# A change to a kernel

A Trainium2 kernel in raw Bass. Each change is traced through the code before it is run; then its result is given, and at the end why.

## The inputs

From the reference program:

~~~python
D_MODEL = 2048
BATCH = 1
SEQ = 256
DEPTH = 1
CHUNK = 64
HEAD_DIM = 128
N_MIX_HEADS = D_MODEL // HEAD_DIM
SB_HEADS = N_MIX_HEADS // 2
RET_HEADS = N_MIX_HEADS - SB_HEADS
SB_WIDTH = SB_HEADS * HEAD_DIM
RET_WIDTH = RET_HEADS * HEAD_DIM
MIX_WIDTH = SB_WIDTH + RET_WIDTH
IN_WIDTH = 3 * SB_WIDTH + 4 * RET_WIDTH
Q_BLOCK = 128
ROPE_THETA = 10000.0
PEER_HEADS = 8
PEER_KEYS = 128
PEER_EXPERTS = PEER_KEYS * PEER_KEYS
PEER_KEY_DIM = 256
PEER_HALF = PEER_KEY_DIM // 2
PEER_TOPK = 16
PEER_TOKEN_BLOCK = 128
LN_EPS = 1e-5
NORM_EPS = 1e-6
DEEPNORM_ALPHA = (2.0 * DEPTH) ** 0.25
DEEPNORM_BETA = (8.0 * DEPTH) ** -0.25
kernel_name = 'hybrid_sb_retention_peer_block'
_drawn_inputs = setup_inputs
def setup_inputs(seed: int = 0) -> dict:
    key = jax.random.key(seed)
    ks = jax.random.split(key, 14)
    f32 = jnp.float32
    def nrm(k, shape, scale):
        return scale * jax.random.normal(k, shape, f32)
    return {
        'x': jax.random.normal(ks[0], (BATCH, SEQ, D_MODEL), f32),
        'w_in': nrm(ks[1], (DEPTH, D_MODEL, IN_WIDTH), D_MODEL ** -0.5),
        'sb_norm_w': 1.0 + nrm(ks[2], (DEPTH, SB_WIDTH), 0.02),
        'ret_norm_w': 1.0 + nrm(ks[3], (DEPTH, RET_WIDTH), 0.02),
        'w_out': nrm(ks[4], (DEPTH, MIX_WIDTH, D_MODEL), DEEPNORM_BETA * MIX_WIDTH ** -0.5),
        'ln1_w': 1.0 + nrm(ks[5], (DEPTH, D_MODEL), 0.02),
        'ln1_b': nrm(ks[6], (DEPTH, D_MODEL), 0.02),
        'w_pq': nrm(ks[7], (DEPTH, D_MODEL, PEER_HEADS * PEER_KEY_DIM), D_MODEL ** -0.5),
        'sub_keys': nrm(ks[8], (DEPTH, PEER_HEADS, 2, PEER_KEYS, PEER_HALF), PEER_HALF ** -0.5),
        'expert_u': nrm(ks[9], (DEPTH, PEER_EXPERTS, D_MODEL), D_MODEL ** -0.5),
        'expert_v': nrm(ks[10], (DEPTH, PEER_EXPERTS, D_MODEL), DEEPNORM_BETA),
        'ln2_w': 1.0 + nrm(ks[11], (DEPTH, D_MODEL), 0.02),
        'ln2_b': nrm(ks[12], (DEPTH, D_MODEL), 0.02),
    }
def setup_inputs(seed=0):
    import zlib
    import numpy as np
    out = dict(_drawn_inputs(seed))
    spreads = {}
    factors = {'ret_norm_w': 3.145, 'ln2_w': 8.46, 'ln2_b': 8.457, 'sb_norm_w': 2.842}
    for name, (base, spread) in spreads.items():
        noise = np.random.default_rng([zlib.crc32(name.encode()), seed]).standard_normal(out[name].shape)
        drawn = base * np.exp(spread * noise) if base else spread * noise
        out[name] = __import__('jax').numpy.asarray(drawn.astype(out[name].dtype))
    for name, factor in factors.items():
        out[name] = (out[name] * factor).astype(out[name].dtype)
    return out
~~~

## The kernel

This version passes the check below. Parts that the changes do not touch are left out, as marked.

~~~python
from contextlib import ExitStack
import numpy as np
import concourse.bass as bass
from concourse import mybir
P = 128
SEQ, D = 256, 2048
TB = SEQ // P
KT = D // P
HD = 128
SBH, RTH = 8, 8
INW = 3 * SBH * HD + 4 * RTH * HD
CHUNK = 64
PH, PKEYS, TOPK = 8, 128, 16
SETS = 2 * PH
EXPERTS = PKEYS * PKEYS
NT = EXPERTS // P
COLS = 512
# ... lines 18 to 27 left out
RAWS, SPLITS = 4, 4
PAIRS = NT // 2
PAIRS_A = 18
# ... lines 31 to 35 left out
ROUND = TB * TOPK
GATE_SLOTS = 3
ZEROS = 24
PACKED = TOPK // 2
# ... lines 40 to 50 stand in the diff
APPLIED_AHEAD = 48
AT_MIX0, AT_MIX1, AT_X1 = 24, 11, 3
HALF = KT // 2
HELD = 4
HELD_AT = NT - HELD
END_LOADS = 40
SHIFTS, RSTDS = 0, 4
ROWS = 4
DMA1, DMA4 = 16, 16
X1_OUT = 16 * TB * 2 * ROWS
# ... lines 61 to 63 left out
KEY_BANK = (0, 1, 6, 7)
AT_Q, AT_SCORE, AT_Q_OUT = 3, 6, 8
Q_RANK = Q_PQ + KT + 8
SCORED = (11, 12, 27, 28, 43, 44)
# ... lines 68 to 74 stand in the diff
    with ctx:
        base = 16640
        def at(name, shape, dt, offset):
            return nc.alloc_sbuf_tensor_at(name, [P, *shape], dt, offset=offset)
        A_HI, A_LO = base, base + 16384
        RAW, SPL = base + 32768, base + 49152
        KEEP = base + 65536
        W0 = KEEP + 15872
        act_both = at("act_both", [KT, 2, SEQ], f32r, A_HI)
        act_hi, act_lo = act_both[:, :, 0, :], act_both[:, :, 1, :]
        raw = at("raw", [RAWS, 2, COLS], f32, RAW)
        split_hi = at("split_hi", [SPLITS, COLS], f32r, SPL)
        split_lo = at("split_lo", [SPLITS, COLS], f32r, SPL + 8192)
        small = at("small", [2, P], f32, KEEP)
        places = at("places", [TB, P], u32, KEEP + 1024)
        stats = at("stats", [256], f32, KEEP + 4096)
        moments = at("moments", [TB, RTH, 2], f32, W0 + 127616)
        soft_a = at("soft_a", [2, 384], f32, KEEP + 5120)
        pick_n = at("pick_n", [3, TB, P], f32, KEEP + 5120)
        gates = [at(f"gates{i}", [2, DENSE], f32, KEEP + (1024, 2560, 13312)[i]) for i in range(GATE_SLOTS)]
        picked = at("picked", [3, HB], u32, KEEP + 14848)
# ... lines 96 to 102 stand in the diff
        v_hi = at("v_hi", [UNITS, UNIT], f32r, SPL)
        v_tiles = [at(f"v_tile{i}", [UNIT], f32, W0 + 98304 + 4096 * i if i < AHEAD else RAW + 4096 * (i - AHEAD))
                   for i in range(RING)]
        v_lo = [at(f"v_lo{i}", [UNIT], f32r, W0 + 98304 + 4096 * i if i < AHEAD else RAW + 4096 * (i - AHEAD))
# ... lines 107 to 111 left out
        cst = at("cst", [4608], f32, W0 + 90112)
# ... lines 113 to 130 left out
        T0 = W0 + 114688
# ... lines 132 to 147 left out
        low_moved = at("low_moved", [4, COLS], f32, A_HI + 8192)
        ln2w = at("ln2w", [D], f32, W0)
        ln2b = at("ln2b", [D], f32, W0 + 8192)
# ... lines 151 to 163 stand in the diff
        cos_t = cst[:, 0:256].rearrange("p (b d) -> p b d", b=TB)
        sin_t = cst[:, 256:512].rearrange("p (b d) -> p b d", b=TB)
        decay = cst[:, 512:3584].rearrange("p (h q) -> p h q", h=RTH)
        tri = cst[:, 3584:3712]
# ... lines 168 to 170 left out
        def sem(name):
            return ctx.enter_context(nc.semaphore(name))
# ... lines 173 to 180 left out
        score_free = sem("score_free")
        gelu_done = sem("gelu_done")
        half_out = sem("half_out")
        x_in = [sem(f"x_in{i}") for i in range(4)]
        small_in, tab_in, keys_in, ln1_in, ln2_in = (sem(n) for n in ("small_in", "tab_in", "keys_in", "ln1_in", "ln2_in"))
        norms_in, x1_out, x1_in, y_stored = (sem(n) for n in ("norms_in", "x1_out", "x1_in", "y_stored"))
# ... lines 187 to 211 left out
        values_ready = sem("values_ready")
        act_out = [sem(f"act_out{i}") for i in range(4)]
# ... lines 214 to 219 stand in the diff
        row_used, half_moved, own_summed = sem("row_used"), sem("half_moved"), sem("own_summed")
        low_ready, low_out, low_added, own_rows = (
# ... lines 222 to 227 left out
        MEAN, VAR, RSTD, NHALF, SHIFT, BN, TOKEN, PLACE = 0, 16, 48, 80, 112, 160, 240, 242
        class Chain:
            def __init__(self, eng, s):
                self.eng, self.sem, self.n = eng, s, 0
            def step(self, instruction):
                self.n += 1
                instruction.then_inc(self.sem, 1)
                self.eng.wait_ge(self.sem, self.n)
            def add(self, instruction):
                self.n += 1
                instruction.then_inc(self.sem, 1)
# ... lines 239 to 244 stand in the diff
            return ap[:, n % 2, n // 2 * 1024:n // 2 * 1024 + 1024]
        def fill_place(f):
# ... lines 247 to 257 left out
        def _(sp):
            def dense(view, first_q, g, wait, col=None, between=None):
                for kk in range(KT // 2):
                    if between:
                        between(kk)
                    if wait or kk >= RAWS:
                        sp.wait_ge(lo_ready, g * KT + first_q + 2 * kk + 2 - 2 * RAWS)
# ... lines 265 to 270 left out
            def out_pair(pair, between):
                for n in range(4 * HALF // 2):
                    between(n)
                    kind, g, k = n // HALF, n % HALF // (HALF // 2), n % (HALF // 2)
# ... lines 275 to 290 left out
            def u_pair(i):
                for k in range(RAWS):
                    sp.wait_ge(lo_ready, raw_free_at(k, i - 1))
                    u_half(i, k)
# ... lines 295 to 337 left out
            def store_x1(b):
                def between(kk):
                    h, r = kk // ROWS, kk % ROWS
                    part = slice(h * 1024 + r * 256, h * 1024 + r * 256 + 256)
                    sp.dma_start(x1_dram[:, b, part], x1_cols[:, b, part]).then_inc(x1_out, 16)
                return between
            for g in range(1, G_PQ):
                by_rows(g, True, store_x1(g - 1) if g <= TB else None)
# ... lines 346 to 355 stand in the diff
            with sp.Fori(PREFETCH + AHEAD, PAIRS) as i:
                u_pair(i)
            for k in range(RAWS):
                sp.wait_ge(lo_ready, raw_free_at(k, PAIRS - 1))
# ... lines 360 to 365 left out
            sp.dma_start(ln2w[:, :], ln2_w.partition_broadcast(P)).then_inc(ln2_in, 16)
            v_pairs(END_LOADS, END_LOADS + 3)
            sp.dma_start(ln2b[:, :], ln2_b.partition_broadcast(P)).then_inc(ln2_in, 16)
            v_pairs(END_LOADS + 3, END_LOADS + 6)
            sp.wait_ge(x1_out, X1_OUT)
            sp.dma_start(x1_back[:, FULL, :], x1_dram[:, FULL, :]).then_inc(x1_in, 16)
            v_pairs(END_LOADS + 6, END_LOADS + 9)
            sp.dma_start(x1_back[HB:P, PART, :], x1_dram[0:HB, PART, :]).then_inc(x1_in, 16)
            sp.dma_start(x1_back[0:HB, PART, :], x1_dram[HB:P, PART, :]).then_inc(x1_in, 16)
            v_pairs(END_LOADS + 9, PAIRS)
            sp.wait_ge(row_used, STEPS)
            sp.dma_start(row_half[0:HB, :], row_sum[HB:P, :]).then_inc(half_moved, 16)
# ... lines 378 to 381 left out
            for b, q, ready, count in ((PART, 0, y_ready, 1), (PART, 1, y_ready, 2), (PART, 2, y_last, 1),
# ... lines 383 to 385 left out
                part = y_out[:, b, q * COLS:(q + 1) * COLS]
# ... lines 387 to 393 left out
        def _(pe):
# ... lines 395 to 573 left out
            def turn_q(j):
# ... lines 575 to 578 left out
                for i in range(4):
                    col = (n * 4 + i) * P
                    last = nc.tensor.transpose(ps[:, 4 + b, i * P:(i + 1) * P], q_nat[:, b, col:col + P], ident)
                last.then_inc(turned, 1)
            def score(j):
# ... lines 584 to 587 left out
                for i in range(4):
                    last = nc.tensor.matmul(ps[:, 6 + b, i * P:(i + 1) * P], q_t[:, n * 4 + i, b * P:(b + 1) * P],
                                            keys_t[:, n * 4 + i, :], start=True, stop=True)
                last.then_inc(sc_ready, 1)
# ... lines 592 to 606 left out
                        score(j)
            def score_pair(pair, after=None, parity=0):
# ... lines 609 to 621 stand in the diff
                        pe.wait_ge(score_free, pair * 2 + (t - 1))
                    for q in two:
                        pe.wait_ge(hi_ready, pair * 8 + (Q_U + q + 1))
                        for i in range(3 if q % 4 == 3 else 4):
                            wide(first + t, q, i)
                    for q in two:
                        pe.wait_ge(lo_ready, pair * 8 + (Q_U + q + 1))
                        for i in range(4):
                            last = narrow(first + t, q, i)
                        if q % 4 == 3:
                            last = wide(first + t, q, 3)
                        last.then_inc(split_free, 1)
# ... lines 634 to 647 left out
            def value_tile(j, t, first=False):
                pe.wait_ge(w_lo, j + 1)
                for unit in range(2):
                    hi, lo = v_hi[:, (2 * t + unit) % UNITS, :], v_lo[(2 * t + unit) % RING]
                    pe.wait_ge(v_lo_ready, j * 2 + (unit + 1))
                    for q in (2 * unit, 2 * unit + 1):
                        if first:
                            pe.wait_ge(score_free, NT + q - 1)
                        cols = slice(q % 2 * COLS, q % 2 * COLS + COLS)
                        for b in range(TB):
                            last = value_product(wsplit[:, t % 4, :], q, hi[:, cols], lo[:, cols], b, first, False)
# ... lines 659 to 680 left out
        def _(act):
# ... lines 682 to 862 left out
            def split_u(pair, q):
# ... lines 864 to 866 left out
                nc.scalar.activation(split_hi[:, q % SPLITS, :], raw[:, q // 2, q % 2, :], ACT.Copy).then_inc(hi_ready, 1)
            def second_half_out(pair, t, parity):
                bank = 2 * parity + t
# ... lines 870 to 880 stand in the diff
                n = pair * 2 + t
# ... lines 882 to 888 stand in the diff
                    if after is not None:
                        after(q)
                    if q == 6 and not (isinstance(pair, int) and pair == 0):
                        gelu(pair, -2, 2 - 2 * parity)
                    if q == 7 and not (isinstance(pair, int) and pair == 0):
                        store_act(pair, -2, 2 - 2 * parity)
                second_half_out(pair, 0, parity)
                if kept is not None:
                    keep_set(*kept)
                if staged_set is not None:
                    stage_set(*staged_set)
                for q in range(4):
                    split_u(pair + 1, q)
                    if q == 2 and not (isinstance(pair, int) and pair == 0):
                        gelu(pair, -1, 3 - 2 * parity)
                    if q == 3 and not (isinstance(pair, int) and pair == 0):
                        store_act(pair, -1, 3 - 2 * parity)
                second_half_out(pair, 1, parity)
            act.wait_ge(x1_out, X1_OUT)
# ... lines 908 to 933 left out
            with act.Fori(PAIRS_A // 2 - 3, PAIRS_A // 2 - 1) as i:
                for s in range(2):
                    u_pair(i * 2 + s, s)
            u_pair(PAIRS_A - 2, 0)
            u_pair(PAIRS_A - 1, 1)
# ... lines 939 to 944 stand in the diff
                if q == 6:
                    gelu(PAIRS - 1, -2, 0)
                if q == 7:
                    store_act(PAIRS - 1, -2, 0)
            second_half_out(PAIRS - 1, 0, 1)
            def split_w(pair):
                slot, j = pair % 2 * 2, 2 * pair
                act.wait_ge(applied, pair + 1)
                if pair == 1:
                    for bank in range(4):
                        act.wait_ge(act_out[bank], 16 + 8 * PAIRS)
                    act.wait_ge(score_free, NT + 2)
# ... lines 957 to 961 left out
            def split_v(unit):
                if unit < UNITS:
                    act.wait_ge(split_free, Q_V + SPLITS - 2 * (1 - unit % 2))
# ... lines 965 to 967 left out
                nc.scalar.activation(v_hi[:, unit % UNITS, :], v_tiles[unit % RING][:, :], ACT.Copy).then_inc(v_hi_ready, 1)
# ... lines 969 to 1020 left out
        def _(dve):
# ... lines 1022 to 1203 left out
            def to_columns(n, c0, c1):
                blk, cols = n % 2, slice(n // 2 * 1024, n // 2 * 1024 + 1024)
                dve.wait_ge(v_chain, chain.n)
                some = slice(P * c0, P * c1)
# ... lines 1208 to 1242 left out
            def split_u(pair, q):
                dve.wait_ge(hi_ready, pair * 8 + (Q_U + q + 1))
                vec.tensor_tensor(split_lo[:, q % SPLITS, :], raw[:, q // 2 % RAWS, q % 2, :],
                                  split_hi[:, q % SPLITS, :].bitcast(f32), ALU.subtract).then_inc(lo_ready, 1)
# ... lines 1247 to 1253 stand in the diff
                    add_halves(pair, -1, 3 - 2 * parity)
                split_u(pair, 2 * k + 1)
# ... lines 1256 to 1258 left out
                def add(self, instruction):
                    self.n += 1
                    instruction.then_inc(v_chain, 1)
                    return self.n
# ... lines 1263 to 1268 left out
            dve.sem_inc(score_free, 2)
            c0 = chain.n
            def rank_set(lc, h, s, pair=None):
                n = h * 2 + s
                cols = [head_s[:, s, c, :] for c in range(2)]
# ... lines 1274 to 1313 left out
            for s in range(2):
                rank_set(lc, PH // 2, s, s + 1)
            assert lc.n == TOP_STEPS, lc.n
            with dve.Fori(PH // 2 + 1, PH) as i:
                lc = LoopChain(i, c0, TOP_STEPS)
# ... lines 1319 to 1336 stand in the diff
                chain.step(vec.tensor_scalar(pos_i[:, 0, :, :], pos_u[:, :, :], 4, None, ALU.logical_shift_right))
                chain.step(vec.tensor_scalar(pos_i[:, 1, :, :], pos_u[:, :, :], TOPK - 1, None, ALU.bitwise_and))
                chain.step(vec.tensor_copy(ps[:, 6, :],
# ... lines 1340 to 1375 left out
            def softmax_end():
                dve.wait_ge(exp_ready, 1)
                chain.step(vec.tensor_reduce(gsum[:, 0, :], best[:, :, :], AX.X, ALU.add))
                chain.step(vec.reciprocal(gsum[:, 1, :], gsum[:, 0, :]))
                vec.tensor_tensor(pick_n[:, 2, :, :].rearrange("p b (h k) -> p (b h) k", k=TOPK), best[:, :, :],
                                  gsum[:, 1, :].unsqueeze(2).to_broadcast([P, TB * PH, TOPK]), ALU.mult
                                  ).then_inc(topk_done, 1)
# ... lines 1383 to 1389 stand in the diff
                    chain.add(vec.scalar_tensor_tensor(
# ... lines 1391 to 1400 stand in the diff
                vec.tensor_copy(places_u[HB:P, :, :], places_f[HB:P, :, :]).then_inc(places_ready, 1)
                vec.tensor_copy(places[:, :, :], pick_n[:, 1, :, :]).then_inc(topk_done, 1)
            assert SOFT + 1 + TB * PH // 2 == PAIRS_A - 1
# ... lines 1404 to 1406 left out
            dve.wait_ge(lo_ready, Q_U + 8 * PAIRS_A)
            add_halves(PAIRS_A - 1, 0, 2)
            for k in range(2):
# ... lines 1410 to 1417 stand in the diff
            split_two(PAIRS - 1, 1, 2)
            split_two(PAIRS - 1, 1, 3)
            add_halves(PAIRS - 1, 0, 2)
            def split_w(pair):
                slot, j = pair % 2 * 2, 2 * pair
                dve.wait_ge(w_hi, 2 * pair + 2)
                vec.tensor_tensor(wsplit[:, slot:slot + 2, LO0:LO0 + DENSE], wexp[:, j:j + 2, :],
                                  wsplit[:, slot:slot + 2, HI0:HI0 + DENSE].bitcast(f32), ALU.subtract).then_inc(w_lo, 2)
            def split_v(unit):
                dve.wait_ge(v_hi_ready, unit + 1)
                vec.tensor_tensor(v_lo[unit % RING][:, :], v_tiles[unit % RING][:, :],
                                  v_hi[:, unit % UNITS, :].bitcast(f32), ALU.subtract).then_inc(v_lo_ready, 1)
            def add_row(j):
                dve.wait_ge(row_in[j % ROW_SLOTS], 32 * (j // ROW_SLOTS + 1))
                dve.wait_ge(weight_ready, j // W_GROUP + 1)
                row, weight = rows[j % ROW_SLOTS][:, :], picked_w[:, j:j + 1]
                if j == 0:
                    vec.tensor_scalar(row_sum[:, :], row, weight, None, ALU.mult).then_inc(row_used, 1)
                else:
                    dve.wait_ge(row_used, j)
                    vec.scalar_tensor_tensor(out=row_sum[:, :], in0=row, scalar=weight, in1=row_sum[:, :],
                                             op0=ALU.mult, op1=ALU.add).then_inc(row_used, 1)
# ... lines 1440 to 1444 left out
            done = 0
            for pair in range(1, HELD_AT // 2):
                split_w(pair)
                for n in range(4):
                    split_v(4 * pair + n)
                    if (n == 1 or n == 3 and pair % 12 == 8) and pair > FIRST_STEP and done < STEPS:
                        add_row(done)
                        done += 1
            assert done == STEPS, done
            split_w(PAIRS - 2)
            for n in range(2 * HELD):
                half, t, unit = n // HELD, n % HELD, 2 * HELD_AT + n
                dve.wait_ge(v_hi_ready, unit + 1)
                vec.tensor_tensor(v_lo[unit % RING][:, :], v_tiles[unit % RING][:, :],
                                  end_hi[:, t, 2 * half:2 * half + 2, :].bitcast(f32).rearrange("p a c -> p (a c)"),
                                  ALU.subtract).then_inc(v_lo_ready, 1)
# ... lines 1461 to 1484 left out
            def end_norm(b, q):
                acc, cols = ps[:, 4 * b + q, :], slice(q * COLS, (q + 1) * COLS)
# ... lines 1487 to 1506 left out
        def _(pool):
# ... lines 1508 to 1553 left out
            def end_affine(b, q, n):
                pool.wait_ge(last_scaled, SHIFTS + n + 1)
                part, cols = y_out[:, b, q * COLS:(q + 1) * COLS], slice(q * COLS, (q + 1) * COLS)
# ... lines 1557 to 1559 left out
            for n in range(6):
                pool.wait_ge(var_ready, n + 1)
                first, w = ((0, 16), (0, 16), (0, 1), (1, 1), (PART, 1), (FULL, 1))[n]
                eng.tensor_tensor(stats[:, RSTD + first:RSTD + first + w], stats[:, VAR + first:VAR + first + w],
                                  stats[:, NHALF:NHALF + w], ALU.pow).then_inc(rstd_ready, 1)
                if n == 1:
                    pool.wait_ge(norms_in, 32)
                    for b in range(TB):
# ... lines 1568 to 1570 left out
                        cols = slice(INW - RTH * HD, INW)
                        eng.tensor_tensor(proj[:, b, cols], proj[:, b, cols], norm_w[:, SBH * HD:D], ALU.mult
                                          ).then_inc(gate_weighted, 1)
                if n == 3:
                    def split_lo_u(pair, q):
                        pool.wait_ge(hi_ready, pair * 8 + (Q_U + q + 1))
                        eng.tensor_tensor(split_lo[:, q % SPLITS, :], raw[:, q // 2, q % 2, :],
                                          split_hi[:, q % SPLITS, :].bitcast(f32), ALU.subtract).then_inc(lo_ready, 1)
                    pool.wait_ge(lo_ready, Q_RANK)
                    with pool.Fori(Q_RANK // 8, Q_U // 8) as i:
                        for q in range(8):
                            pool.wait_ge(hi_ready, i * 8 + (q + 1))
                            eng.tensor_tensor(split_lo[:, q % SPLITS, :], raw[:, q // 2, q % 2, :],
                                              split_hi[:, q % SPLITS, :].bitcast(f32), ALU.subtract).then_inc(lo_ready, 1)
                    for q in range(8):
                        split_lo_u(0, q)
                    with pool.Fori(1, PAIRS_A) as i:
# ... lines 1588 to 1611 stand in the diff
                                pool.wait_ge(scattered[b], 16 * per_head[b] * h)
# ... lines 1613 to 1618 stand in the diff
                        slot = pair % GATE_SLOTS
                        eng.dma_start(gates[slot][:, :, :], gate_tiles[:, 2 * pair:2 * pair + 2, :]).then_inc(gate_in[slot], 16)
                    def apply_gates(pair):
                        slot = pair % GATE_SLOTS
                        pool.wait_ge(gate_in[slot], 16 * (pair // GATE_SLOTS + 1))
                        pool.wait_ge(gelu_done, pair * 2 + 2)
                        part = wexp[:, 2 * pair:2 * pair + 2, :]
                        eng.tensor_tensor(part, part, gates[slot][:, :, :], ALU.mult).then_inc(applied, 1)
# ... lines 1627 to 1636 left out
                    def load_acts(k):
                        for j in range(k * W_GROUP, (k + 1) * W_GROUP):
                            eng.indirect_dma_start(picked_act[:, j:j + 1], None, act_dram,
                                                   bass.IndirectOffsetOnAxis(ap=picked[:, 2, j:j + 1], axis=0)
                                                   ).then_inc(act_in[k % 2], 16)
# ... lines 1642 to 1649 stand in the diff
                        apply_gates(pair)
                    pool.wait_ge(v_free, 1)
                    for j in range(2):
                        load_row(j)
                    for bank in range(4):
                        pool.wait_ge(act_out[bank], 16 + 8 * PAIRS)
                    for k in range(2):
# ... lines 1657 to 1662 stand in the diff
                        weigh(k)
                        if k + 1 < W_GROUPS:
                            load_acts(k + 1)
                        for j in range(k * W_GROUP + ROW_SLOTS - W_GROUP, k * W_GROUP + ROW_SLOTS):
                            load_row(j)
                            if pair < PAIRS:
                                apply_gates(pair)
# ... lines 1670 to 1672 left out
                    eng.tensor_tensor(row_sum[0:HB, :], row_sum[0:HB, :], row_half[0:HB, :], ALU.add).then_inc(own_summed, 1)
                    pool.wait_ge(x1_in, X1_IN)
                    for q in range(4):
                        part = x1_back[HB:P, PART, q * COLS:(q + 1) * COLS]
                        pool.wait_ge(low_in[q], 16)
                        eng.tensor_tensor(part, part, low_moved[HB:P, q, :], ALU.add).then_inc(low_added, 1)
# ... lines 1679 to 1682 left out
def constant_tables():
# ... lines 1684 to 1691 left out
    seen = (i // CHUNK) >= (j // CHUNK)
# ... lines 1693 to 1697 left out
    cst = np.concatenate([by_block(cos), by_block(sin), decay, (r >= c), np.ones((P, P)), causal,
                          np.where(causal, 0.0, BIG)], -1).astype(np.float32)
    small = np.stack([np.eye(P), np.broadcast_to(np.arange(P), (P, P))], 1).astype(np.float32)
    return np.ascontiguousarray(cst), np.ascontiguousarray(small)
def columns_first(u):
    tiles = u.reshape(PAIRS, 2, P, 2, KT // 2, P)
    return np.ascontiguousarray(tiles.transpose(0, 1, 3, 5, 4, 2)).reshape(PAIRS * RAWS * P, 2 * COLS)
_INS = ["x", "w_in", "sb_norm_w", "ret_norm_w", "w_out", "ln1_w", "ln1_b", "w_pq", "sub_keys",
        "expert_u", "expert_v", "ln2_w", "ln2_b"]
def kernel(**inputs):
    import concourse.bacc as _bacc
    from concourse.bass_utils import run_bass_kernel_spmd as _run
# ... lines 1710 to 1717 stand in the diff
    args.append(nc.dram_tensor("out_y", (1, SEQ, D), mybir.dt.float32, kind="ExternalOutput").ap())
    layer_kernel(nc, *args)
    r = _run(nc, [arrays], core_ids=[0])
    return r.results[0]["out_y"]
~~~

## The check

Each version is built for the chip and then run in the instruction-level simulator with its race detector on. The run must end, and the outputs must be finite and agree with the reference within bounds. A version can fail by a data race, a semaphore race, a deadlock, NaN or inf, wrong values, a read of memory that it has not written, or a refusal by the build. The simulator fills memory that was never written with NaN and refuses most reads of bytes that still belong to an earlier tile.

## Change 1, to the kernel above

~~~diff
--- before.py
+++ after.py
@@ -40,11 +40,15 @@
 FULL, PART = 0, 1
 HB = P // 2
 DENSE = P + HB
+OWN = HB // 2
+UT = DENSE + OWN
+DOT_SLOTS, DOT_AT = 2, 22
+DOTS = OWN * PKEYS // P
 HI0, LO0, LOD, HID, WCOLS = 0, DENSE, DENSE + P, 2 * DENSE, 2 * DENSE + HB
 STEPS = HB
 ROW_SLOTS = 3
 UNIT, UNITS, RING, AHEAD = 2 * COLS, 4, 12, 8
-PREFETCH = 30
+PREFETCH = 55
 W_GROUP = 4
 W_GROUPS = STEPS // W_GROUP
 FIRST_STEP = 2
@@ -68,7 +72,7 @@
 STAGED = (12, 13, 17, 22, 28, 30, 34, 39, 45)
 KEPT = (17, 22, 26, 30, 34, 39, 44)
 def layer_kernel(nc, x, w_in, sb_norm_w, ret_norm_w, w_out, ln1_w, ln1_b, w_pq, sub_keys,
-                 u_tiles, expert_v, ln2_w, ln2_b, tables, small_tables, out):
+                 expert_u, expert_v, ln2_w, ln2_b, tables, small_tables, u_tiles, out):
     f32, f32r, u32 = mybir.dt.float32, mybir.dt.float32r, mybir.dt.uint32
     ACT, ALU, AX = mybir.ActivationFunctionType, mybir.AluOpType, mybir.AxisListType
     ctx = ExitStack()
@@ -96,7 +100,10 @@
         picked_gate = at("picked_gate", [HB], f32, KEEP + 15616)
         picked_act = at("picked_act", [HB], f32, KEEP + 12544)
         picked_w = at("picked_w", [HB], f32, KEEP + 12288)
-        halves = at("halves", [4, SEQ], f32, KEEP + 9216)
+        halves = at("halves", [4, UT], f32, KEEP + 9216)
+        dot_rows = at("dot_rows", [DOTS], u32, KEEP + 8192)
+        dots = at("dots", [2, DOTS], f32, KEEP + 12800)
+        dot_act = at("dot_act", [HB], f32, KEEP + 13056)
         zeros = at("zeros", [4, SEQ], f32, KEEP + 9216)
         wsplit = at("wsplit", [4, WCOLS], f32r, KEEP + 5120)
         wexp = at("wexp", [NT, DENSE], f32, W0)
@@ -151,13 +158,15 @@
         x1_back = at("x1_back", [TB, D], f32, W0 + 16384)
         y_out = at("y_out", [TB, D], f32, W0 + 65536)
         end_hi = at("end_hi", [HELD, 4, COLS], f32r, W0 + 32768)
-        places_f = at("places_f", [3, P], f32, T0)
-        places_u = at("places_u", [3, P], u32, T0 + 1536)
+        places_f = at("places_f", [4, P], f32, T0)
+        places_u = at("places_u", [4, P], u32, T0 + 2048)
+        x1_own = at("x1_own", [D], f32, W0 + 98304 + 8192)
+        u_slots = [at(f"u_rows{i}", [D], f32, W0 + 98304 + 16384 + 8192 * i) for i in range(DOT_SLOTS)]
         ps = ctx.enter_context(nc.psum_tensor("ps", [P, 8, COLS], f32))
         x1_dram = nc.dram_tensor("x1_dram", (P, TB, D), f32, kind="Internal").ap()
         gate_dram = nc.dram_tensor("gate_dram", (P * NT * DENSE, 1), f32, kind="Internal").ap()
         gate_tiles = gate_dram.rearrange("(p n t) a -> p n (t a)", p=P, n=NT)
-        act_dram = nc.dram_tensor("act_dram", (P * NT * HB, 1), f32, kind="Internal").ap()
+        act_dram = nc.dram_tensor("act_dram", (P * NT * OWN, 1), f32, kind="Internal").ap()
         gate_runs = gate_dram.rearrange("(p m) a -> p (m a)", p=P)
         act_tiles = act_dram.rearrange("(p n t) a -> p n (t a)", p=P, n=NT)
         ident, iota = small[:, 0, :], small[:, 1, :]
@@ -214,6 +223,9 @@
         picked_in, packed_in = sem("picked_in"), sem("packed_in")
         v_raw = [sem(f"v_raw{i}") for i in range(RING)]
         v_hi_ready, v_lo_ready, v_free = (sem(n) for n in ("v_hi_ready", "v_lo_ready", "v_free"))
+        own_in, dot_used, dot_summed, dot_gelu, dot_in = (
+            sem(n) for n in ("own_in", "dot_used", "dot_summed", "dot_gelu", "dot_in"))
+        u_row_in = [sem(f"u_row_in{i}") for i in range(DOT_SLOTS)]
         places_ready, weight_ready = sem("places_ready"), sem("weight_ready")
         act_in = [sem(f"act_in{i}") for i in range(2)]
         row_in = [sem(f"row_in{i}") for i in range(ROW_SLOTS)]
@@ -239,6 +251,7 @@
         w_in_v = w_in.rearrange("l (k p) n -> (l p) k n", p=P)
         w_out_v = w_out.rearrange("l (k p) n -> (l p) k n", p=P)
         w_pq_v = w_pq.rearrange("l (k p) n -> (l p) k n", p=P)
+        u_v = expert_u.rearrange("l e d -> (l e) d")
         v_v = expert_v.rearrange("l e d -> (l e) d")
         v_halves = expert_v.rearrange("l e (h d) -> (l e h) d", h=2)
         def x_piece(ap, n):
@@ -346,10 +359,16 @@
             for k in range(RAWS):
                 sp.wait_ge(lo_ready, Q_U - 2 * RAWS + 2 * k + 2)
                 u_half(0, k)
-            with sp.Fori(1, PREFETCH) as i:
+            with sp.Fori(1, DOT_AT - 1) as i:
                 u_pair(i)
-            sp.wait_ge(picked_in, 64)
+            sp.wait_ge(picked_in, 128)
             sp.wait_ge(topk_done, 2)
+            sp.wait_ge(x1_out, X1_OUT)
+            for g in range(4):
+                sp.dma_start(x1_own[OWN * g:OWN * g + OWN, :], x1_dram[P - OWN:P, PART, :]).then_inc(own_in, 16)
+            with sp.Fori(DOT_AT - 1, PREFETCH) as i:
+                u_pair(i)
+            sp.wait_ge(dot_used, 2 * DOTS)
             for u in range(AHEAD):
                 u_pair(PREFETCH + u)
                 v_unit(u)
@@ -609,13 +628,13 @@
                 first = 2 * parity
                 def wide(bank, q, i):
                     k = q % 4 * 4 + i
-                    return nc.tensor.matmul(ps[:, bank, :], split_hi[:, q % SPLITS, i * P:(i + 1) * P],
-                                            act_both[:, k, :, :].rearrange("p a t -> p (a t)"), start=k == 0,
-                                            stop=k == KT - 1)
+                    return nc.tensor.matmul(ps[:, bank, 0:2 * UT].rearrange("p (a t) -> p a t", a=2),
+                                            split_hi[:, q % SPLITS, i * P:(i + 1) * P], act_both[:, k, :, 0:UT],
+                                            start=k == 0, stop=k == KT - 1)
                 def narrow(bank, q, i):
                     k = q % 4 * 4 + i
-                    return nc.tensor.matmul(ps[:, bank, 0:SEQ], split_lo[:, q % SPLITS, i * P:(i + 1) * P],
-                                            act_hi[:, k, :], start=False, stop=False)
+                    return nc.tensor.matmul(ps[:, bank, 0:UT], split_lo[:, q % SPLITS, i * P:(i + 1) * P],
+                                            act_hi[:, k, 0:UT], start=False, stop=False)
                 for n in range(4):
                     t, two = n // 2, (2 * n, 2 * n + 1)
                     if n % 2 == 0 and not (isinstance(pair, int) and pair < 2):
@@ -870,11 +889,11 @@
                 act.wait_ge(split_free, pair * 8 + (Q_U + SPLITS + 4 * t + 4))
                 if not (isinstance(pair, int) and pair < 2):
                     act.wait_ge(act_out[bank], pair * 8 + (16 - 8 * parity))
-                nc.scalar.activation(halves[:, bank, :], ps[:, bank, SEQ:2 * SEQ], ACT.Copy).then_inc(half_out, 1)
+                nc.scalar.activation(halves[:, bank, :], ps[:, bank, UT:2 * UT], ACT.Copy).then_inc(half_out, 1)
             def gelu(pair, t, bank):
                 act.wait_ge(score_free, pair * 2 + (t + 3))
                 row = wexp[:, bass.ds(pair * 2 + t, 1), :].rearrange("p a t -> p (a t)")
-                own = halves[:, bank, DENSE:SEQ]
+                own = halves[:, bank, DENSE:UT]
                 nc.scalar.activation(own, own, ACT.Gelu).then_inc(own_gelu, 1)
                 nc.scalar.activation(row, halves[:, bank, 0:DENSE], ACT.Gelu).then_inc(gelu_done, 1)
             def store_act(pair, t, bank):
@@ -882,7 +901,7 @@
                 act.wait_ge(own_gelu, n + 1)
                 act.wait_ge(gelu_done, n + 1)
                 nc.scalar.dma_start(act_tiles[:, bass.ds(n, 1), :].rearrange("p a t -> p (a t)"),
-                                    halves[:, bank, DENSE:SEQ]).then_inc(act_out[bank], 16)
+                                    halves[:, bank, DENSE:UT]).then_inc(act_out[bank], 16)
             def u_pair(pair, parity, kept=None, staged_set=None, after=None):
                 for q in range(4, 8):
                     split_u(pair, q)
@@ -939,6 +958,8 @@
             with act.Fori(PAIRS_A // 2, PAIRS // 2 - 1) as i:
                 for s in range(2):
                     u_pair(i * 2 + s, s)
+            act.wait_ge(dot_summed, 1)
+            nc.scalar.activation(dots[:, 0, :], dots[:, 0, :], ACT.Gelu).then_inc(dot_gelu, 1)
             u_pair(PAIRS - 2, 0)
             for q in range(4, 8):
                 split_u(PAIRS - 1, q)
@@ -1247,7 +1268,7 @@
             def add_halves(pair, t, bank):
                 n = pair * 2 + t
                 dve.wait_ge(half_out, n + 1)
-                vec.tensor_tensor(halves[:, bank, :], ps[:, bank, 0:SEQ], halves[:, bank, :], ALU.add).then_inc(score_free, 1)
+                vec.tensor_tensor(halves[:, bank, :], ps[:, bank, 0:UT], halves[:, bank, :], ALU.add).then_inc(score_free, 1)
             def split_two(pair, parity, k):
                 split_u(pair, 2 * k)
                 if k == 2:
@@ -1319,18 +1340,31 @@
                 for s in range(2):
                     rank_set(lc, i, s, i * 2 + (s + 1 - PH))
             chain.n += PH * TOP_STEPS
-            def u_pair(pair, parity):
+            def dot(j, slot, half):
+                cols = slice(half * UNIT, half * UNIT + UNIT)
+                part = u_slots[slot][:, cols]
+                vec.scalar_tensor_tensor(out=part, in0=part, scalar=1.0, in1=x1_own[:, cols], op0=ALU.mult, op1=ALU.mult,
+                                         accum_out=dots[:, half, bass.ds(j, 1)]).then_inc(dot_used, 1)
+            def u_pair(pair, parity, j=None):
                 for k in (2, 3):
                     split_two(pair, parity, k)
+                    if j is not None and k == 2:
+                        dve.wait_ge(u_row_in[parity], pair * 8 - (DOT_AT + parity) * 8 + 16)
+                        dot(j, parity, 0)
                 add_halves(pair, 0, 2 * parity)
                 for k in (4, 5):
                     split_two(pair, parity, k)
+                    if j is not None and k == 4:
+                        dot(j, parity, 1)
             def softmax_start():
                 dve.wait_ge(set_kept, TB * PH + 2)
                 chain.step(vec.tensor_tensor(rest[:, 0:P], ident, iota, ALU.mult))
                 chain.step(vec.tensor_reduce(stats[:, TOKEN:TOKEN + 1], rest[:, 0:P], AX.X, ALU.add))
                 chain.step(vec.tensor_scalar(stats[:, TOKEN + 1:TOKEN + 2], stats[:, TOKEN:TOKEN + 1], float(P), None, ALU.add))
-                chain.add(vec.tensor_scalar(stats[:, PLACE:PLACE + 1], stats[:, TOKEN:TOKEN + 1], float(HB), None, ALU.subtract))
+                chain.add(vec.tensor_scalar(stats[HB:HB + OWN, PLACE:PLACE + 1], stats[HB:HB + OWN, TOKEN:TOKEN + 1],
+                                            float(HB), None, ALU.subtract))
+                chain.add(vec.tensor_scalar(stats[HB + OWN:P, PLACE:PLACE + 1], stats[HB + OWN:P, TOKEN:TOKEN + 1],
+                                            float(HB + OWN), None, ALU.subtract))
                 chain.step(vec.tensor_copy(gsum[:, 0, :], best[:, :, 0]))
                 vec.tensor_tensor(best[:, :, :], best[:, :, :], gsum[:, 0, :].unsqueeze(2)
                                   .to_broadcast([P, TB * PH, TOPK]), ALU.subtract).then_inc(best_ready, 1)
@@ -1383,7 +1417,7 @@
             def places_out():
                 chain.add(vec.scalar_tensor_tensor(out=places_f[HB:P, 0, :], in0=pick_n[HB:P, 0, PART, :], scalar=float(P),
                                                    in1=pick_n[HB:P, 1, PART, :], op0=ALU.mult, op1=ALU.add))
-                chain.step(vec.scalar_tensor_tensor(out=places_f[HB:P, 2, :], in0=pick_n[HB:P, 0, PART, :], scalar=float(HB),
+                chain.step(vec.scalar_tensor_tensor(out=places_f[HB:P, 2, :], in0=pick_n[HB:P, 0, PART, :], scalar=float(OWN),
                                                     in1=stats[HB:P, PLACE:PLACE + 1].to_broadcast([HB, P]),
                                                     op0=ALU.mult, op1=ALU.add))
                 for b in range(TB):
@@ -1391,10 +1425,11 @@
                         out=pick_n[:, 0, b, :], in0=pick_n[:, 0, b, :], scalar=float(DENSE),
                         in1=stats[:, TOKEN + b:TOKEN + b + 1].to_broadcast([P, P]), op0=ALU.mult, op1=ALU.add))
                 chain.step(vec.scalar_tensor_tensor(out=places_f[HB:P, 2, :], in0=pick_n[HB:P, 1, PART, :],
-                                                    scalar=float(NT * HB), in1=places_f[HB:P, 2, :],
+                                                    scalar=float(NT * OWN), in1=places_f[HB:P, 2, :],
                                                     op0=ALU.mult, op1=ALU.add))
                 chain.step(vec.scalar_tensor_tensor(out=pick_n[:, 1, :, :], in0=pick_n[:, 1, :, :], scalar=float(NT * DENSE),
                                                     in1=pick_n[:, 0, :, :], op0=ALU.mult, op1=ALU.add))
+                chain.add(vec.tensor_copy(places_f[HB:P, 3, :], places_f[HB:P, 0, :]))
                 chain.add(vec.tensor_scalar(places_f[HB:P, 1, :], places_f[HB:P, 0, :], 2.0, 1.0, ALU.mult, ALU.add))
                 dve.wait_ge(v_chain, chain.n)
                 chain.step(vec.tensor_scalar(places_f[HB:P, 0, :], places_f[HB:P, 0, :], 2.0, None, ALU.mult))
@@ -1410,8 +1445,17 @@
                 split_u(PAIRS_A, 2 * k)
                 split_u(PAIRS_A, 2 * k + 1)
             dve.wait_ge(x1_out, X1_OUT)
-            dve.wait_ge(picked_in, 64)
-            with dve.Fori(PAIRS_A // 2, PAIRS // 2 - 1) as i:
+            dve.wait_ge(picked_in, 128)
+            with dve.Fori(PAIRS_A // 2, DOT_AT // 2) as i:
+                for s in range(2):
+                    u_pair(i * 2 + s, s)
+            dve.wait_ge(own_in, 64)
+            with dve.Fori(DOT_AT // 2, (DOT_AT + DOTS) // 2) as i:
+                for s in range(2):
+                    u_pair(i * 2 + s, s, i * 2 + (s - DOT_AT))
+            dve.wait_ge(dot_used, 2 * DOTS)
+            vec.tensor_tensor(dots[:, 0, :], dots[:, 0, :], dots[:, 1, :], ALU.add).then_inc(dot_summed, 1)
+            with dve.Fori((DOT_AT + DOTS) // 2, PAIRS // 2 - 1) as i:
                 for s in range(2):
                     u_pair(i * 2 + s, s)
             u_pair(PAIRS - 2, 0)
@@ -1588,24 +1632,41 @@
                         for q in range(8):
                             split_lo_u(i, q)
                     per_head = (TOPK, PACKED)
+                    def load_u_row(j):
+                        if j >= DOT_SLOTS:
+                            pool.wait_ge(dot_used, 2 * (j - DOT_SLOTS) + 2)
+                        eng.indirect_dma_start(u_slots[j % DOT_SLOTS][:, :], None, u_v,
+                                               bass.IndirectOffsetOnAxis(ap=dot_rows[:, j:j + 1], axis=0)
+                                               ).then_inc(u_row_in[j % DOT_SLOTS], 16)
+                    def rows_at(h, b, k):
+                        n = h * sum(per_head) + b * TOPK + k - h * TOPK
+                        j = DOT_SLOTS + (n - 24) // 6
+                        return j if n >= 24 and n % 6 == 0 and j < DOTS else 0
                     def scatter(h, b):
                         for k in range(h * TOPK, h * TOPK + per_head[b]):
                             eng.indirect_dma_start(gate_dram,
                                                    bass.IndirectOffsetOnAxis(ap=places[:, b, k:k + 1], axis=0),
                                                    pick_n[:, 2, b, k:k + 1], None, compute_op=ALU.add
                                                    ).then_inc(scattered[b], 16)
+                            if rows_at(h, b, k):
+                                load_u_row(rows_at(h, b, k))
                     pool.wait_ge(places_ready, 1)
                     pool.wait_ge(topk_done, 2)
                     for half in range(2):
                         to, cols = slice(half * HB, half * HB + HB), slice(half * HB, half * HB + HB)
                         eng.dma_start(picked_gate[to, :], pick_n[HB:P, 2, PART, cols]).then_inc(picked_in, 16)
-                        eng.dma_start(picked[to, :, :], places_u[HB:P, :, cols]).then_inc(picked_in, 16)
+                        eng.dma_start(picked[to, :, :], places_u[HB:P, 0:3, cols]).then_inc(picked_in, 16)
+                    for g in range(4):
+                        eng.dma_start(dot_rows[OWN * g:OWN * g + OWN, :],
+                                      places_u[P - OWN:P, 3, DOTS * g:DOTS * g + DOTS]).then_inc(picked_in, 16)
                     by_head = places[:, PART, :].rearrange("p (h k) -> p h k", h=PH)
                     eng.dma_start(by_head[HB:P, :, 0:PACKED], by_head[0:HB, :, PACKED:TOPK]).then_inc(packed_in, 16)
-                    pool.wait_ge(picked_in, 64)
+                    pool.wait_ge(picked_in, 128)
                     by_head = pick_n[:, 2, PART, :].rearrange("p (h k) -> p h k", h=PH)
                     eng.dma_start(by_head[HB:P, :, 0:PACKED], by_head[0:HB, :, PACKED:TOPK]).then_inc(packed_in, 16)
                     pool.wait_ge(zeroed, 16 * ZEROS)
+                    for j in range(DOT_SLOTS):
+                        load_u_row(j)
                     for h in range(PH):
                         for b in range(TB):
                             if h:
@@ -1613,6 +1674,8 @@
                             elif b == PART:
                                 pool.wait_ge(packed_in, 32)
                             scatter(h, b)
+                    for j in range(DOT_SLOTS + (PH * sum(per_head) - 24) // 6, DOTS):
+                        load_u_row(j)
                     for b in range(TB):
                         pool.wait_ge(scattered[b], 16 * per_head[b] * PH)
                     def load_gates(pair):
@@ -1642,8 +1705,21 @@
                     def weigh(k):
                         part = slice(k * W_GROUP, (k + 1) * W_GROUP)
                         pool.wait_ge(act_in[k % 2], 16 * W_GROUP * (k // 2 + 1))
-                        eng.tensor_tensor(picked_w[:, part], picked_act[:, part], picked_gate[:, part], ALU.mult
-                                          ).then_inc(weight_ready, 1)
+                        for half in range(2):
+                            some = slice(half * HB, half * HB + OWN)
+                            last = eng.tensor_tensor(picked_w[some, part], picked_act[some, part], picked_gate[some, part],
+                                                     ALU.mult)
+                        last.then_inc(weight_ready, 1)
+                    def weigh_dots():
+                        pool.wait_ge(dot_gelu, 1)
+                        for g in range(4):
+                            to = slice(g // 2 * HB + OWN, g // 2 * HB + P // 2)
+                            eng.dma_start(dot_act[to, g % 2 * DOTS:g % 2 * DOTS + DOTS],
+                                          dots[OWN * g:OWN * g + OWN, 0, :]).then_inc(dot_in, 16)
+                        pool.wait_ge(dot_in, 64)
+                        for half in range(2):
+                            some = slice(half * HB + OWN, half * HB + HB)
+                            eng.tensor_tensor(picked_w[some, :], dot_act[some, :], picked_gate[some, :], ALU.mult)
                     for slot in range(GATE_SLOTS):
                         load_gates(slot)
                     for pair in range(APPLIED_AHEAD):
@@ -1657,6 +1733,7 @@
                         load_acts(k)
                     for j in range(2, ROW_SLOTS):
                         load_row(j)
+                    weigh_dots()
                     weigh(0)
                     pair = APPLIED_AHEAD
                     for k in range(1, W_GROUPS):
@@ -1710,8 +1787,8 @@
     nc = _bacc.Bacc("TRN2", target_bir_lowering=False, num_devices=1)
     cst, small = constant_tables()
     arrays, args = {}, []
-    named = [(n, columns_first(np.asarray(inputs[n])) if n == "expert_u" else np.ascontiguousarray(inputs[n]))
-             for n in _INS] + [("tables", cst), ("small_tables", small)]
+    named = [(n, np.ascontiguousarray(inputs[n])) for n in _INS] + [("tables", cst), ("small_tables", small),
+                                                                     ("u_tiles", columns_first(np.asarray(inputs["expert_u"])))]
     for name, a in named:
         arrays[f"in_{name}"] = a
         args.append(nc.dram_tensor(f"in_{name}", a.shape, mybir.dt.from_np(a.dtype), kind="ExternalInput").ap())
~~~

### Trace

1. Hunks in diff order.
- Constants: OWN=32, UT=224, DOT_SLOTS=2, DOT_AT=22, DOTS=32; PREFETCH goes 30→55.
- Signature: `expert_u` returns as a raw input and `u_tiles` is placed after `small_tables`.
- KEEP: `halves` narrows to [4,224]; `dot_rows`, `dots`, `dot_act` are added.
- T0 area: `places_f/u` grow to 4 rows; `x1_own` and two `u_slots` are added; `act_dram` uses OWN.
- Seven semaphores and the view `u_v` are added.
- SP: waits, the `x1_own` load and the split Fori.
- PE: 224-column operands. ACT: 224-wide halves, and Gelu on `dots`.
- DVE: `dot`, two PLACE writes, a fourth place row, and the loop split in three.
- Pool: `load_u_row` among the scatters, `dot_rows` DMAs, `weigh` by quadrants, `weigh_dots`.
- Host: the input list.

2. KEEP bytes. `halves` is 4*224*4=3584, at 9216..12800. `dots` is 256 bytes, 12800..13056; `dot_act` is 13056..13312; `gates2` starts at 13312. `dot_rows` is 8192..8320, after `pick_n` (5120..8192). Can `zeros` (9216..13312) still be in use when `dots` is written? The first `dot` needs `u_row_in`, and Pool loads rows only after `pool.wait_ge(zeroed, 16 * ZEROS)`. That closes it. Hidden tenants of 8192..9216 are not shown; `wsplit` covers that range anyway.

3. `wsplit` slots 0 and 1 (5120..8704) cover `dot_rows`. ACT reaches `split_w` after `act.wait_ge(dot_summed, 1)`. DVE raises that after 64 `dot_used`, hence after every `u_row_in`, so the offset reads are over.

4. Upper area. `x1_own` is W0+106496..114688, and the slots are 114688..122880 and 122880..131072. T0=W0+114688, so slot 0 covers `places_f` and `places_u` (T0..T0+4096). Can a row overwrite `places_u` while it is being copied? Its copies are two `picked` and four `dot_rows` DMAs; with two `picked_gate` DMAs that is 8*16=128. Pool waits `picked_in, 128` before `load_u_row(0)`. The count matches. `cst` (to W0+108544) under `x1_own` holds early tables, and SP waits `topk_done, 2` first. The hidden lines between 113 and 147 may name further tenants; none is visible as live.

5. `v_tiles` 2 to 7 cover `x1_own` and the slots. SP loads them only after `sp.wait_ge(dot_used, 2 * DOTS)`, which is 64 and includes the last multiply on both slots. The old `topk_done` and `picked_in` waits remain earlier on SP.

6. SP trips. Fori(1,21) loads pairs 1..20, then `x1_own`, then Fori(21,55) loads 21..54. The next eight are 55..62, and Fori(63,64) loads 63: no pair is skipped. Does SP stop too early for the last dot? For pair 53, `dot(j, parity, 1)` follows `split_two(..., 4)`, which needs pair 54's first quarters. Pair 54 is issued before the `dot_used` wait, so this is not a cycle.

7. DVE trips. Pairs 18..21 run plain. i=11..26 gives pairs 22..53 and j=0..31. The wait is `pair * 8 - (DOT_AT + parity) * 8 + 16`: pair 22 gives 16, pair 23 on slot 1 gives 16, pair 24 gives 32, pair 53 gives 53*8-184+16=256=16*16. Each slot receives 16 loads, so the last value is exact. The plain loop then runs 54..61 and the two tail pairs follow.

8. Pool trips. n runs 0..191: n=24 loads row 2, n=30 row 3, n=186 row 29, and the tail `range(30, 32)` loads 30 and 31. Reload of row 2 waits `dot_used` 2, both halves of row 0; row 31 waits 60, both halves of row 29. Two loads on one slot are therefore never in flight together, and the shared counter is safe. While blocked, Pool owes DVE nothing for pairs ≥18, because DVE does those low splits itself; ACT needs `applied` only after its splits of all the pairs. SP's `picked_in` wait is met before the row loop. No cycle is found.

9. Place arithmetic. `places_f[3]` copies the expert number before row 0 is doubled, and `dve.wait_ge(v_chain, chain.n)` stands between them. `dot_rows[32g+t, c]` is expert column 32g+c of token 96+t of PART, and `x1_own` has that same token on partition 32g+t. The product pairs the right operands. `act_dram` indices use pick0*32 + pick1*NT*32 + PLACE, with PLACE p-64 or p-96. Tokens 96..127 fetch an in-range but unwanted value, and `weigh` does not use those partitions.

10. `dot_act`: g=0,1 go to partitions 32..63, columns 0..31 and 32..63; g=2,3 go to 96..127. That matches `picked_gate`, whose partition half*64+32+t holds token 96+t. `weigh` fills 0..31 and 64..95, `weigh_dots` the others: all 128 partitions of `picked_w` are written.

11. `weigh_dots` multiplies carry no increment. Is DVE's read of `picked_w` ordered after them? `weigh(0)` follows on Pool with `weight_ready`. The Trainium skill says each Q7 core begins the next Pool instruction after finishing its own share of the last, and completion joins all eight cores. The later increment thus covers the earlier writes. `picked_w` lies under `halves` bank 3 (11904..12800); Pool has waited `act_out` 16+8*PAIRS on all banks first.

12. `dots`: partial sums go to separate columns and halves. The DVE addition waits `dot_used` 64, ACT's Gelu waits `dot_summed`, and Pool's DMA waits `dot_gelu`. ACT's wait comes after its pairs 18..61 and DVE raises it after pair 53. The meaning of `accum_out` with `op1=ALU.mult` as a sum is not shown.

13. PE. Wide writes 448 columns, under the 512-column bank limit; narrow writes 0:224 after wide k=0 has started the bank. ACT reads 224:448 and DVE reads 0:224 after `half_out`. DVE's add has one PSUM input, as the Trainium skill requires.

14. Does `x1_dram` hold unscaled x1? It is stored from `x1_cols`, whose production is left out; the residual scale is likewise hidden. The printed lines do not contradict it. On the host, thirteen names, two tables and `u_tiles` match the signature in order.

15. No visible fault remains. The riskiest access is the row load into slot 0 over `places_u`, closed by `pool.wait_ge(picked_in, 128)`. Remaining doubt is the hidden tenants of T0+3072..4096, the scale of `x1_cols` and the accumulator form. The forecast is a pass.

Verdict before the run: it passes the check (chance of passing: 76 in 100).

### Result

The version failed with a data race.

~~~text
RaceCondition: Serialization hazard (Pool instruction with Q7 core 0 reading SBUF partitions 32-47 then Pool instruction with Q7 core 2 reading SBUF partitions 32-47): the earlier instruction is Pool instruction #579 and engine Pool is only synchronized with Pool instructions through #559 when the current instruction issues; two Q7 cores both reading, or both writing, the same 16 SBUF partitions at the same time can corrupt data and hang the Pool engine (seen on trn2 hardware). Make the Pool engine wait for the earlier instruction's completion before it issues the current one.
Earlier instruction:
I-11998 :  PL TensorTensor wait:S[dot_in]>=64 out=[dt.float32@picked_w_65_set+2048:[[64, 32], [1, 64]]] in=[dt.float32@dot_act_69_set+2048:[[64, 32], [1, 64]], dt.float32@picked_gate_63_set+2048:[[64, 32], [1, 64]]] op=AluOpType.mult 
Current instruction:
I-12008 :  PL DMACopy out=[dt.float32@picked_act_64_set+8:[[64, 128], [1, 1]]] in=[dt.float32@act_dram_set:[[1, 524288], [1, 1]], dt.uint32@picked_62_set+136:[[192, 128], [1, 1]], R[Pool_last_index_12006]] queue=qPoolDynamic mode=Copy oob_is_err=True cce_op=AluOpType.bypass single_packet=False ant_dge_precooked=False  update:S[act_in0]+=16
~~~

## Trying a fix

The message names the `weigh_dots` multiply from partition 32: Q7 cores count from the operand's start, so core 0 reads 32-47. The later DMA is `load_acts(2)`, `j` = 8 (128 + 8 = 136), whose offset read gives 32-47 to core 2. Pool is synchronized through #559 only, so #579 may still run. Neither multiply increments anything, and `act_in` counts other work. `weigh` repeats the slip: its second half starts at 64, so cores 0 and 1 take 64-95, which cores 4 and 5 take in full-width work, sixteen times. The split by `half` set this off. A repair can use matching core shares or waits around every shifted product. Full-width `weigh` is chosen: the Gelu results go through `act_dram` to where `load_acts` fetches them, and no shifted multiply remains.

~~~diff
--- before.py
+++ after.py
@@ -104,5 +104,4 @@
         dot_rows = at("dot_rows", [DOTS], u32, KEEP + 8192)
         dots = at("dots", [2, DOTS], f32, KEEP + 12800)
-        dot_act = at("dot_act", [HB], f32, KEEP + 13056)
         zeros = at("zeros", [4, SEQ], f32, KEEP + 9216)
         wsplit = at("wsplit", [4, WCOLS], f32r, KEEP + 5120)
@@ -167,7 +166,8 @@
         gate_dram = nc.dram_tensor("gate_dram", (P * NT * DENSE, 1), f32, kind="Internal").ap()
         gate_tiles = gate_dram.rearrange("(p n t) a -> p n (t a)", p=P, n=NT)
-        act_dram = nc.dram_tensor("act_dram", (P * NT * OWN, 1), f32, kind="Internal").ap()
+        act_dram = nc.dram_tensor("act_dram", (P * NT * OWN + OWN * PKEYS, 1), f32, kind="Internal").ap()
         gate_runs = gate_dram.rearrange("(p m) a -> p (m a)", p=P)
-        act_tiles = act_dram.rearrange("(p n t) a -> p n (t a)", p=P, n=NT)
+        act_tiles = act_dram[0:P * NT * OWN, :].rearrange("(p n t) a -> p n (t a)", p=P, n=NT)
+        dot_tiles = act_dram[P * NT * OWN:P * NT * OWN + OWN * PKEYS, :].rearrange("(t q) a -> t (q a)", t=OWN)
         ident, iota = small[:, 0, :], small[:, 1, :]
         cos_t = cst[:, 0:256].rearrange("p (b d) -> p b d", b=TB)
@@ -1365,5 +1365,5 @@
                                             float(HB), None, ALU.subtract))
                 chain.add(vec.tensor_scalar(stats[HB + OWN:P, PLACE:PLACE + 1], stats[HB + OWN:P, TOKEN:TOKEN + 1],
-                                            float(HB + OWN), None, ALU.subtract))
+                                            float(PKEYS), float(P * NT * OWN - (HB + OWN) * PKEYS), ALU.mult, ALU.add))
                 chain.step(vec.tensor_copy(gsum[:, 0, :], best[:, :, 0]))
                 vec.tensor_tensor(best[:, :, :], best[:, :, :], gsum[:, 0, :].unsqueeze(2)
@@ -1430,4 +1430,6 @@
                 chain.step(vec.scalar_tensor_tensor(out=pick_n[:, 1, :, :], in0=pick_n[:, 1, :, :], scalar=float(NT * DENSE),
                                                     in1=pick_n[:, 0, :, :], op0=ALU.mult, op1=ALU.add))
+                chain.add(vec.tensor_scalar(places_f[HB + OWN:P, 2, :], iota[HB + OWN:P, :],
+                                            stats[HB + OWN:P, PLACE:PLACE + 1], None, ALU.add))
                 chain.add(vec.tensor_copy(places_f[HB:P, 3, :], places_f[HB:P, 0, :]))
                 chain.add(vec.tensor_scalar(places_f[HB:P, 1, :], places_f[HB:P, 0, :], 2.0, 1.0, ALU.mult, ALU.add))
@@ -1706,19 +1708,12 @@
                         part = slice(k * W_GROUP, (k + 1) * W_GROUP)
                         pool.wait_ge(act_in[k % 2], 16 * W_GROUP * (k // 2 + 1))
-                        for half in range(2):
-                            some = slice(half * HB, half * HB + OWN)
-                            last = eng.tensor_tensor(picked_w[some, part], picked_act[some, part], picked_gate[some, part],
-                                                     ALU.mult)
-                        last.then_inc(weight_ready, 1)
-                    def weigh_dots():
+                        eng.tensor_tensor(picked_w[:, part], picked_act[:, part], picked_gate[:, part], ALU.mult
+                                          ).then_inc(weight_ready, 1)
+                    def store_dots():
                         pool.wait_ge(dot_gelu, 1)
                         for g in range(4):
-                            to = slice(g // 2 * HB + OWN, g // 2 * HB + P // 2)
-                            eng.dma_start(dot_act[to, g % 2 * DOTS:g % 2 * DOTS + DOTS],
+                            eng.dma_start(dot_tiles[:, g * DOTS:g * DOTS + DOTS],
                                           dots[OWN * g:OWN * g + OWN, 0, :]).then_inc(dot_in, 16)
                         pool.wait_ge(dot_in, 64)
-                        for half in range(2):
-                            some = slice(half * HB + OWN, half * HB + HB)
-                            eng.tensor_tensor(picked_w[some, :], dot_act[some, :], picked_gate[some, :], ALU.mult)
                     for slot in range(GATE_SLOTS):
                         load_gates(slot)
@@ -1730,9 +1725,9 @@
                     for bank in range(4):
                         pool.wait_ge(act_out[bank], 16 + 8 * PAIRS)
+                    store_dots()
                     for k in range(2):
                         load_acts(k)
                     for j in range(2, ROW_SLOTS):
                         load_row(j)
-                    weigh_dots()
                     weigh(0)
                     pair = APPLIED_AHEAD
~~~

Every `weigh` again starts at partition 0, so its core shares match those of the gate products and offset reads. The four stores end at `dot_in` 64 before any `load_acts`. Token 96+t, pick q is fetched at 524288 + 128t + q, exact in fp32 and inside the enlarged tensor of 528384. New risks are slicing the DRAM view before `rearrange`, one more step on `chain`, and value faults later in the run that the first fault hid. Chance of passing: 80 in 100.

The patched version passed the check.

The run confirms that the hazard is gone once the products of `weigh_dots` are folded into a full-width `weigh`, and that the values agree by way of `act_dram`; the patched version was not run on a chip. The patch cures the fault. It keeps the row loads and dot products, but gives up the direct move to `dot_act` and its overlap with the first act loads: `load_acts(0)` and `load_acts(1)` now wait for `dot_in`. The enlarged tensor and the new place numbers were not tested apart.

## Why change 1 failed

The deciding rule is in the message: two Q7 cores both reading, or both writing, the same 16 partitions need a completion wait between their Pool instructions. Different bytes do not help. Before the change `weigh` used `picked_w[:, part]`, start 0, so core k kept its own partitions. The hazard is real on trn2, so a chip run could be corrupted or hang (this kernel on a chip: not run).

The trace in hindsight. Step 11 is where it went wrong. Of what follows the products, it asked only whether DVE's read of `picked_w` was ordered, and answered "The later increment thus covers the earlier writes." That concerns a consumer on another engine. The Pool instructions that follow the product were never set beside it, and the step never asked which partitions each core serves.

The same paragraph of the Trainium skill that step 11 used warns that consecutive Pool instructions are no barrier between cores. The slices of the products start at 0, 32, 64 and 96, where the old line used all partitions. Listing the next Pool accesses up to `load_acts(k + 1)` would have shown a 128-partition operand and no wait on the product.

Steps 8 and 10 hold. Step 15 named the wrong access as the riskiest, and its "No visible fault remains" and its forecast of a pass were false: the shifted slices and the missing wait are in the printed lines.

To carry over. When the start partition of a Pool compute instruction's operands changes, recount which Q7 core serves which 16 partitions. Then take each Pool instruction before or after it, descriptor-offset reads by indirect DMAs included, in which another core reads partitions that it reads or writes partitions that it writes. Look for a wait on the completion of the earlier of the two before the later one issues. A read of bytes that another core wrote needs such a wait too.
